# A change to a kernel

A Trainium2 kernel in raw Bass. Each change is traced through the code before it is run; then its result is given, and at the end why.

## The inputs

From the reference program:

~~~python
D_MODEL = 1024
BATCH = 1
SEQ = 512
DEPTH = 1
DEC_BATCH = 8
DEC_SEQ = 1
PAST_LEN = 4096
PAGE_SIZE = 128
N_HEADS_A = 4
DK_A = 128
DV_A = 256
MLSTM_CHUNK = 128
D_B = 1024
N_GROUPS_B = 4
DG_B = D_B // N_GROUPS_B
CHUNK_B = 128
D_FF = 2816
CONV_W = 3
EPS = 1e-6
P_IN = 2 * N_HEADS_A * DK_A + 2 * N_HEADS_A * DV_A + 2 * N_HEADS_A + 2 * D_B + 2 * D_MODEL
kernel_name = "hybrid_mlstm_gmlp_convffn_step"
_drawn_inputs = setup_inputs
def setup_inputs(seed: int = 0) -> dict:
    key = jax.random.key(seed)
    ks = jax.random.split(key, 24)
    nrm = jax.random.normal
    f32 = jnp.float32
    inp = {}
    inp['x_prompt'] = nrm(ks[0], (BATCH, SEQ, D_MODEL), f32)
    inp['x_sample'] = nrm(ks[1], (DEC_BATCH, DEC_SEQ, D_MODEL), f32)
    inp['state_mlstm_C'] = 0.5 * nrm(ks[2], (DEPTH, DEC_BATCH, N_HEADS_A, DV_A, DK_A), f32)
    inp['state_mlstm_n'] = 0.5 * nrm(ks[3], (DEPTH, DEC_BATCH, N_HEADS_A, DK_A), f32)
    inp['state_mlstm_m'] = nrm(ks[4], (DEPTH, DEC_BATCH, N_HEADS_A), f32)
    inp['state_ffn_conv'] = nrm(ks[5], (DEPTH, DEC_BATCH, CONV_W - 1, 2 * D_FF), f32)
    inp['w_in'] = nrm(ks[6], (DEPTH, D_MODEL, P_IN), f32) * D_MODEL ** -0.5
    inp['b_igate'] = -1.0 + 0.1 * nrm(ks[7], (DEPTH, N_HEADS_A), f32)
    inp['b_fgate'] = 3.0 + 0.1 * nrm(ks[8], (DEPTH, N_HEADS_A), f32)
    inp['g_norm1'] = 1.0 + 0.05 * nrm(ks[9], (DEPTH, D_MODEL), f32)
    inp['g_vnorm'] = 1.0 + 0.05 * nrm(ks[10], (DEPTH, D_B), f32)
    inp['w_spatial'] = 0.5 * nrm(ks[11], (DEPTH, N_GROUPS_B, CHUNK_B, CHUNK_B), f32) * CHUNK_B ** -0.5
    inp['b_spatial'] = 1.0 + 0.1 * nrm(ks[12], (DEPTH, N_GROUPS_B, CHUNK_B), f32)
    inp['w_branch_a'] = nrm(ks[13], (DEPTH, N_HEADS_A * DV_A, D_MODEL), f32) * (N_HEADS_A * DV_A) ** -0.5
    inp['w_branch_b'] = nrm(ks[14], (DEPTH, D_B, D_MODEL), f32) * D_B ** -0.5
    inp['w_out'] = nrm(ks[15], (DEPTH, D_MODEL, D_MODEL), f32) * D_MODEL ** -0.5
    inp['g_norm2'] = 1.0 + 0.05 * nrm(ks[16], (DEPTH, D_MODEL), f32)
    inp['w_up'] = nrm(ks[17], (DEPTH, D_MODEL, 2 * D_FF), f32) * D_MODEL ** -0.5
    inp['conv_w'] = nrm(ks[18], (DEPTH, CONV_W, 2 * D_FF), f32) * CONV_W ** -0.5
    inp['conv_b'] = 0.02 * nrm(ks[19], (DEPTH, 2 * D_FF), f32)
    inp['w_down'] = nrm(ks[20], (DEPTH, D_FF, D_MODEL), f32) * D_FF ** -0.5
    inp['g_final'] = 1.0 + 0.05 * nrm(ks[21], (D_MODEL,), f32)
    return inp
def setup_inputs(seed=0):
    import zlib
    import numpy as np
    out = dict(_drawn_inputs(seed))
    spreads = {}
    factors = {'conv_b': 4.364}
    for name, (base, spread) in spreads.items():
        noise = np.random.default_rng([zlib.crc32(name.encode()), seed]).standard_normal(out[name].shape)
        drawn = base * np.exp(spread * noise) if base else spread * noise
        out[name] = __import__('jax').numpy.asarray(drawn.astype(out[name].dtype))
    for name, factor in factors.items():
        out[name] = (out[name] * factor).astype(out[name].dtype)
    return out
~~~

## The kernel

This version passes the check below. Parts that the changes do not touch are left out, as marked.

~~~python
from contextlib import ExitStack
import concourse.bass as bass
from concourse import mybir
F32 = mybir.dt.float32
F32R = mybir.dt.float32r
ALU = mybir.AluOpType
ACT = mybir.ActivationFunctionType
AX_X = mybir.AxisListType.X
P = 128
D_MODEL, SEQ, NB = 1024, 512, 8
NH, DK, DV = 4, 128, 256
NG, D_FF, CONV_W = 4, 2816, 3
EPS = 1e-6
TOK = SEQ + NB
HALF = TOK // 2
KT = D_MODEL // P
NC = SEQ // P
FT = D_FF // P
# ... lines 19 to 26 left out
S_V = S_K + NH
S_O = S_V + 8
S_BY = S_O + 8
S_AY = S_BY + 16
S_WO = S_AY + 16
S_UP = S_WO + 8
S_DN = S_UP + 2 * FT
DN_CUTS = (0, 8, 15, 22)
N_SLOTS = S_DN + 3 * KT
PARTS = (slice(0, 280), slice(280, TOK))
Y_DVE = (5, 6)
CH = 120
XN_AT = ((), (), (), (), (0, 1), (2, 3), (4, 5), (6, 7))
# ... lines 40 to 45 stand in the diff
class At:
    def __init__(self, c, i=None, s=0):
        self.c, self.i, self.s = c, i, s
    def __call__(self, extra=0):
        return self.c + extra if self.i is None else self.i * self.s + (self.c + extra)
    def half(self, extra=0):
        return self.c // 2 + extra if self.i is None else self.i * (self.s // 2) + (self.c // 2 + extra)
    def plus(self, k):
        return At(self.c + k, self.i, self.s)
def hybrid_layer(nc, ins, outs):
    with ExitStack() as ctx:
# ... lines 57 to 59 left out
        assert fence is not None
        def at(name, shape, offset, dt=F32):
            return nc.alloc_sbuf_tensor_at(name, shape, dt, offset=base + offset)
        def sb(name, shape, dt=F32):
            return ctx.enter_context(nc.sbuf_tensor(name, shape, dt))
        def sem(name):
            return ctx.enter_context(nc.semaphore(name))
        XB = KT * TOK * 4
        xh = at("xh", [P, KT, TOK], 0, F32R)
        xl = at("xl", [P, KT, TOK], XB, F32R)
# ... lines 70 to 80 left out
        mh = at("mh", [P, KT, TOK], 2 * XB, F32R)
        ml = at("ml", [P, KT, TOK], 3 * XB, F32R)
# ... lines 83 to 92 left out
        hah = at("hah", [P, KT, TOK], 4 * XB, F32R)
        hal = at("hal", [P, KT, TOK], 5 * XB, F32R)
# ... lines 95 to 109 left out
        M0 = 6 * XB
        x0 = at("x0", [P, KT, TOK], M0)
        c_ring = at("c_ring", [P, 4, KT, DK], M0)
        merged = at("merged", [P, KT, TOK], M0)
        x1 = at("x1", [P, KT, TOK], M0)
        Q0 = 7 * XB
        qT = at("qT", [P, NH, TOK], Q0)
        k_tok = at("k_tok", [P, NC, NH, DK], Q0 + 8320)
        v_tok = at("v_tok", [P, NC, NH, DVA], Q0 + 16512)
        sd = at("sd", [P, NH, NC, P], Q0 + 32960)
        G0 = Q0 + 16512
# ... lines 121 to 125 left out
        g3 = at("g3", [P, SEQ], G0 + 10336)
        lfe = at("lfe", [NH, TOK], G0 + 12384)
        nmm = at("nmm", [NH, SEQ], G0 + 14464)
        ghi = at("ghi", [32 + NH, TOK], G0 + 14464)
# ... lines 130 to 135 stand in the diff
        raw = [raw_pair[:, t, :] for t in range(2)]
        whi = [at(f"whi{t}", [P, KT * P], R0 + 8192 + 4096 * t, F32R) for t in range(2)]
        wlo = [at(f"wlo{t}", [P, KT * P], R0 + 16384 + 4096 * t, F32R) for t in range(2)]
        assert R0 + 24576 == ARENA
# ... lines 140 to 144 left out
        assert sp_place is not None
# ... lines 146 to 151 left out
        assert ftmp_place is not None
        ftmp = [nc.alloc_sbuf_tensor_at(f"ftmp{t}", [P, TOK], F32, offset=ftmp_at + 2080 * t) for t in range(2)]
        rbcf = ftmp[0]
        rows = [at("row0", [P, ROWB], 4 * XB), at("row1", [P, ROWB], 4 * XB + 4160), row2,
# ... lines 156 to 158 left out
        assert stage is not None
        def st(name, shape, offset):
            return nc.alloc_sbuf_tensor_at(name, shape, F32, offset=stage_at + offset)
        acct = st("acct", [P, NC, P], 0)
        sqt = st("sqt", [P, NC, P], 2048)
        vst = [st(f"vst{t}", [P, NC, P], 2048 * t) for t in range(2)]
        wq = st("wq", [P, SEQ], 0)
        kv = st("kv", [P, KT, DK], 0)
        hn = [st(f"hn{t}", [P, DV], 1024 * t) for t in range(2)]
        sc = st("sc", [P, NB, 4 * NH], 4096)
        wv = st("wv", [P, NB, KT], 4608)
        wvq = st("wvq", [P, NB, KT], 4864)
        def spare(name, offset):
            return nc.alloc_sbuf_tensor_at(name, [P, P], F32, offset=sp_at + offset)
# ... lines 173 to 178 stand in the diff
        w00 = sb("w00", [P, NG])
        gb = sb("gb", [NH, 2])
        eps = sb("eps", [P, 1])
        unused = sb("unused", [P, 1])
# ... lines 183 to 199 left out
        nd = sb("nd", [P, 2, 3])
        out_ps = [ctx.enter_context(nc.psum_tensor(f"out{t}", [P, 2, 512], F32)) for t in range(2)]
        trp = [ctx.enter_context(nc.psum_tensor(f"trp{t}", [P, NC, P], F32)) for t in range(2)]
        aux = ctx.enter_context(nc.psum_tensor("aux", [P, 2, 512], F32))
# ... lines 204 to 209 stand in the diff
            return slice(W_CUTS[q] * P, W_CUTS[q + 1] * P)
        scratch = nc.dram_tensor("scratch", (NB, ROW), F32).ap()
        maxima = nc.dram_tensor("maxima", (NH, SEQ), F32).ap()
        s_x = [sem(f"x_loaded{k}") for k in range(KT)]
# ... lines 214 to 235 left out
        s_xh = sem("x_hi")
        s_xn = sem("x_lo")
        w_loaded = [sem(f"w_loaded{t}") for t in range(2)]
        w_hi = sem("w_hi")
        w_lo = sem("w_lo")
        done = sem("slots_done")
        evac = [sem(f"bank_emptied{t}") for t in range(2)]
# ... lines 243 to 279 left out
        s_unit = sem("unit_products_done")
        s_st = sem("state_ready")
        s_rd = sem("unit_denominator")
        s_ht = sem("unit_transposed")
        s_p = sem("ha_product")
        s_hah = sem("ha_hi")
        s_hal = sem("ha_lo")
        s_ms = sem("merged_sum")
# ... lines 288 to 293 stand in the diff
        s_acc = sem("norm2_sums")
        s_ss2 = sem("norm2_broadcast")
        s_std2 = sem("norm2_std")
        s_ffl = sem("ffn_consts_loaded")
        s_scv = sem("sample_conv_ready")
# ... lines 299 to 325 left out
        def evacuated(eng, n):
            eng.wait_ge(evac[n.c % 2], n.half(2))
        block = ctx.enter_context(nc.Block())
        @block.sync
        def _(sp):
            def load(n, src, width=KT * P):
                p = n.c % 2
                if n.c >= 2:
                    sp.wait_ge(w_lo, n(-1))
                sp.dma_start(raw[p][:, 0:width], src).then_inc(w_loaded[p], 16)
            def load_slots(first, last):
                with sp.Fori(0, (last - first) // 2) as i:
                    for t in range(2):
                        n = At(first + t, i, 2)
                        load(n, wp[n()])
                if (last - first) % 2:
                    load(At(last - 1), wp[last - 1])
            wp = ins["w_slots"]
            def first_load(q):
                sp.dma_start(raw_pair[:, :, piece(q)], wp[1:3, :, piece(q)].rearrange("t p c -> p t c")).then_inc(s_fw[q], 16)
            def load_x(k):
                sp.dma_start(x0[:, k, :], ins["x_all"][:, k, :]).then_inc(s_x[k], 16)
            sp.dma_start(gains[:, :, :], ins["gains"]).then_inc(s_g, 16)
# ... lines 349 to 352 left out
            for t in range(2):
                sp.dma_start(raw[t][:, piece(2)], wp[1 + t][:, piece(2)]).then_inc(w_loaded[t], 16)
            for k in range(5, KT):
                load_x(k)
            sp.dma_start(gb[:, :], ins["gate_b"]).then_inc(s_const, 16)
            load(At(S_GATE), wp[0])
            load_slots(3, S_K)
            sp.wait_ge(s_xn, KT)
            for b in range(4):
                sp.dma_start(c_ring[:, b, :, :], ins["C_state"][b]).then_inc(s_cl[b], 16)
                load(At(S_K + b), wp[S_K + b])
            load_slots(S_V, S_O)
            sp.wait_ge(s_scr, 16)
            sp.dma_start(sc[:, :, :], scratch[:, ROWB:ROW].unsqueeze(0).broadcast_to([P, NB, 4 * NH])).then_inc(s_scal, 16)
            def load_row(b):
                sp.dma_start(rows[b % 4][:, :], scratch[b:b + 1, 0:ROWB].broadcast_to([P, ROWB])).then_inc(s_bc[b % 4], 16)
            for b in range(3):
                load_row(b)
                load(At(S_O + b), wp[S_O + b])
            sp.wait_ge(tr_done, B_UNIT)
            load_row(3)
            load(At(S_O + 3), wp[S_O + 3])
            for b in range(NB):
                t = b % 4
                sp.wait_ge(s_cn, b + 2)
                sp.dma_start(outs["C_sample"][b], c_ring[:, t, :, :]).then_inc(s_cs[t], 16)
                load(At(S_O + 4 + b), wp[S_O + 4 + b])
                if b + 4 < NB:
# ... lines 381 to 387 stand in the diff
                    load(At(S_DN + s, i, 6), ins["w_dn"][i * 2 + s // 3, :, a * P:b * P], (b - a) * P)
            def store_y(a, j0, j1):
                sp.dma_start(outs["y"][:, j0:j1, PARTS[a]], y[:, j0:j1, PARTS[a]]).then_inc(s_yout, 16)
            sp.wait_ge(s_y, Y_DVE[0])
            store_y(0, 0, Y_DVE[0])
            sp.wait_ge(s_yp, KT - Y_DVE[0])
            store_y(0, Y_DVE[0], KT)
            for j0, j1 in ((0, 1), (1, 3), (3, 5), (5, Y_DVE[1])):
                sp.wait_ge(s_y, Y_DVE[0] + j1)
                store_y(1, j0, j1)
            sp.wait_ge(s_yout, 16 * 8)
        @block.scalar
        def _(act):
            def A(out, in_, func=ACT.Copy, **kw_):
                return act.activation(out, in_, func, **kw_)
            def split(n, width=KT * P):
                p = n.c % 2
                act.wait_ge(w_loaded[p], n.half(1) * 16)
                if n.c >= 2:
                    act.wait_ge(done, n())
                A(whi[p][:, 0:width], raw[p][:, 0:width]).then_inc(w_hi, 1)
            def ready(n):
                act.wait_ge(done, n(2))
            def apart():
                act.wait_ge(done, 1)
            def both(t):
                return t.rearrange("p (a b) -> p a b", a=2)
            def out2(n):
                return out_ps[n.c % 2][:, :, 0:HALF]
# ... lines 417 to 420 left out
            for k in range(3):
                act.dma_start(x0[:, k, :], ins["x_all"][:, k, :]).then_inc(s_x[k], 16)
            act.wait_ge(s_init, 1)
            table_of_sqrt()
            def first_hi(t, q):
                if q < 2:
                    act.wait_ge(s_fw[q], 16)
                else:
                    act.wait_ge(w_loaded[t], 16)
                A(whi[t][:, piece(q)], raw[t][:, piece(q)]).then_inc(s_fh if q < 2 else w_hi, 1)
# ... lines 431 to 437 left out
            for k in range(KT):
                if k == 4:
                    act.wait_ge(w_loaded[0], 32)
                    act.wait_ge(done, At(S_GATE)())
                    A(gate_cols(whi[0]), gate_cols(raw[0])).then_inc(w_hi, 1)
                    A(both(ftmp[0][:, :]), out2(At(S_FIRST))).then_inc(evac[0], 1)
# ... lines 444 to 446 left out
            A(both(ftmp[1][:, :]), out2(At(S_FIRST + 1))).then_inc(evac[1], 1)
            act.wait_ge(s_ss1, 1)
            act.wait_ge(s_init, 1)
            A(both(rbc1[:, :]), aux[:, :, 0:HALF], ACT.Sqrt, bias=eps[:, :], scale=1.0 / D_MODEL).then_inc(s_std, 1)
            ready(At(S_GATE))
            A(both(glo[:, :]), out_ps[0][GW:GW + 32 + NH, :, 0:HALF])
            A(both(ghi[:, :]), out_ps[0][0:32 + NH, :, 0:HALF]).then_inc(evac[0], 1)
            def normed_hi(k):
                act.wait_ge(s_xr, k + 1)
                A(xh[:, k, :], x0[:, k, :], scale=gains[:, 0, k:k + 1]).then_inc(s_xh, 1)
            def vb_gelu(j):
# ... lines 458 to 463 left out
                A(ftmp[j % 2][:, :], ftmp[j % 2][:, :], ACT.Gelu_apprx_tanh).then_inc(s_vbg, 1)
# ... lines 465 to 481 left out
            def q_step(j):
# ... lines 483 to 485 left out
                A(both(qT[:, j, :]), out2(n)).then_inc(evac[n.c % 2], 1)
# ... lines 487 to 493 left out
            def u_step(i, t, first=False):
# ... lines 495 to 504 left out
                A(both(ftmp[t][:, :]), out2(n), ACT.Gelu_apprx_tanh).then_inc(evac[n.c % 2], 1)
                apart()
                act.wait_ge(s_hbp, i * 2 + (t + 1))
                A(hbh[:, j, 0:SEQ], ftmp[t][:, 0:SEQ]).then_inc(s_hbh, 1)
# ... lines 509 to 529 left out
            for h in range(NH):
# ... lines 531 to 540 left out
                A(both(ftmp[h % 2][:, :]), out2(n), scale=DK ** -0.5).then_inc(evac[n.c % 2], 1)
# ... lines 542 to 546 left out
            def v_step(i, t, first=False):
# ... lines 548 to 557 left out
                A(both(ftmp[t][:, :]), out2(n)).then_inc(evac[n.c % 2], 1)
# ... lines 559 to 569 left out
            def o_step(i, t):
# ... lines 571 to 581 left out
                A(both(so[:, b, :]), out2(n), ACT.Sigmoid).then_inc(evac[n.c % 2], 1)
            with act.Fori(0, 2) as i:
# ... lines 584 to 586 left out
            A(hah[:, :, SEQ:TOK], so[:, :, SEQ:TOK]).then_inc(s_hah, 1)
            with act.Fori(0, NC) as c:
                for t in range(4):
# ... lines 590 to 593 left out
                    split(n.plus(2))
                    if t % 2 == 0:
                        ready(n)
                        if t == 0:
                            act.wait_ge(s_hal, 1)
                        A(both(ftmp[t // 2][:, :]), out2(n), ACT.Sigmoid).then_inc(evac[n.c % 2], 1)
                    apart()
# ... lines 601 to 614 stand in the diff
                    split(n.plus(2))
                    apart()
                    act.wait_ge(s_x1, i * 2 + (t + 1))
                    A(x2h[:, i * 2 + t, :], x1[:, i * 2 + t, :], scale=gains[:, 2, bass.ds(i * 2 + t, 1)]).then_inc(s_x2h, 1)
            def up_step(i, first=False, last=False):
                for t in range(2):
                    width = (DN_CUTS[t + 1] - DN_CUTS[t]) * P if last else KT * P
                    n = At(S_UP + t, i, 2)
                    if first and t == 0:
                        act.wait_ge(s_ss2, 1)
                        A(both(rbc2[:, :]), aux[:, :, 0:HALF], ACT.Sqrt, bias=eps[:, :], scale=1.0 / D_MODEL)\
                            .then_inc(s_std2, 1)
                    split(n.plus(2), width)
                    apart()
# ... lines 629 to 642 left out
            def split_last():
                n = At(N_SLOTS - 1)
                act.wait_ge(w_loaded[n.c % 2], n.half(1) * 16)
                act.wait_ge(s_nc, 2 * FT)
                A(whi_last[:, :], raw[n.c % 2][:, 0:LAST]).then_inc(s_wh, 1)
# ... lines 648 to 687 left out
            A(nd[0:CH, 0, 0:2], out_ps[S_DN % 2][0:CH, :, 0], ACT.Sqrt, bias=eps[0:CH, :], scale=1.0 / D_MODEL).then_inc(s_stdf, 1)
# ... lines 689 to 695 left out
        def _(dve):
            TT, TS, STT = dve.tensor_tensor, dve.tensor_scalar, dve.scalar_tensor_tensor
            def low(n, width=KT * P):
                p = n.c % 2
                dve.wait_ge(w_hi, n(1))
                TT(wlo[p][:, 0:width], raw[p][:, 0:width], whi[p][:, 0:width].bitcast(F32), ALU.subtract)\
                    .then_inc(w_lo, 1)
            def ready(n):
                dve.wait_ge(done, n(2))
            def both(t):
                return t.rearrange("p (a b) -> p a b", a=2)
            def out2(n):
                return out_ps[n.c % 2][:, :, 0:HALF]
            dve.memset(eps[:, :], EPS).then_inc(done, 1)
            dve.memset(mrun[:, :], 0.0).then_inc(s_init, 1)
            dve.memset(ones[:, :], 1.0).then_inc(evac[0], 1)
            dve.memset(nd[:, :, :], 0.0).then_inc(evac[1], 1)
# ... lines 713 to 715 left out
            def first_low(t, q):
                if q < 2:
                    dve.wait_ge(s_fh, 2 * q + t + 1)
                else:
                    dve.wait_ge(w_hi, t + 1)
                TT(wlo[t][:, piece(q)], raw[t][:, piece(q)], whi[t][:, piece(q)].bitcast(F32), ALU.subtract)\
                    .then_inc(s_fl if q < 2 else w_lo, 1)
            dve.wait_ge(s_g, 16)
            for k in range(KT):
                dve.wait_ge(s_xuh, k + 1)
                STT(xul[:, k, :], x0[:, k, :], gains[:, 0, k:k + 1], xuh[:, k, :].bitcast(F32),
                    ALU.mult, ALU.subtract).then_inc(s_xu, 1)
# ... lines 728 to 732 left out
            for k in range(2, KT):
                if k == 4:
                    dve.wait_ge(w_hi, At(S_GATE)(1))
                    TT(gate_cols(whi[0], 1), gate_cols(raw[0]), gate_cols(whi[0]).bitcast(F32), ALU.subtract)\
                        .then_inc(w_lo, 1)
# ... lines 738 to 745 left out
            def normed_low(k):
                dve.wait_ge(s_xh, k + 1)
                STT(xl[:, k, :], x0[:, k, :], gains[:, 0, k:k + 1], xh[:, k, :].bitcast(F32),
                    ALU.mult, ALU.subtract).then_inc(s_xn, 1)
            def scaled_vb(j):
# ... lines 751 to 754 left out
                TT(both(ftmp[j % 2][:, :]), out2(n), both(rbc1[:, :]), ALU.mult).then_inc(evac[n.c % 2], 1)
# ... lines 756 to 786 left out
            def gate_outputs():
# ... lines 788 to 791 left out
                last = mmax[:, :].rearrange("h (c t) -> h c t", c=NC)[:, :, P - 1]
# ... lines 793 to 840 left out
            def v_stage(i, t):
                cols = bass.ds(i * 2 * P + t * P, P) if not isinstance(i, int) else slice((i * 2 + t) * P, (i * 2 + t + 1) * P)
# ... lines 843 to 845 left out
            def u_step(i, t, last=False):
# ... lines 847 to 860 left out
                TT(hbl[:, j, 0:SEQ], ftmp[t][:, 0:SEQ], hbh[:, j, 0:SEQ].bitcast(F32), ALU.subtract).then_inc(s_hbl, 1)
# ... lines 862 to 882 left out
            TT(hbl[:, :, SEQ:TOK], us[:, :, :], hbh[:, :, SEQ:TOK].bitcast(F32), ALU.subtract).then_inc(s_hbl, 1)
# ... lines 884 to 977 left out
            TT(hal[:, :, SEQ:TOK], so[:, :, SEQ:TOK], hah[:, :, SEQ:TOK].bitcast(F32), ALU.subtract).then_inc(s_hal, 1)
            with dve.Fori(0, NC) as c:
                for t in range(4):
# ... lines 981 to 988 left out
                    dve.wait_ge(s_unit, c * 4 + (t + 1))
                    STT(state[:, t, :], state[:, t, :], decay[:, c, t:t + 1], aux[:, 0, 0:DVA], ALU.mult, ALU.add)\
                        .then_inc(s_st, 1)
                    low(n.plus(2))
                    dve.wait_ge(s_ht, c * 4 + (t + 1))
                    part = (slice(None), slice(2 * t, 2 * t + 2), bass.ds(c * P, P))
                    TT(so[part], so[part], aux[:, 1, 0:DV].rearrange("p (a b) -> p a b", a=2), ALU.mult).then_inc(s_p, 1)
                    if t % 2 == 1:
                        ready(n)
                        evacuated(dve, n.plus(-1))
                        for r in range(4):
                            dve.wait_ge(s_cs[r], 32)
                        TT(both(merged[:, c * 2 + t // 2, :]), both(ftmp[t // 2][:, :]), out2(n), ALU.mult)\
# ... lines 1002 to 1018 stand in the diff
                    n = At(S_WO + t, i, 2)
                    j = i * 2 + t
                    ready(n)
                    TT(both(x1[:, j, :]), out2(n), both(xres[:, j, :]), ALU.add).then_inc(evac[n.c % 2], 1)
                    dve.drain()
                    dve.nop().then_inc(s_x1, 1)
                    low(n.plus(2))
                    dve.wait_ge(s_x2h, i * 2 + (t + 1))
                    STT(x2l[:, j, :], x1[:, j, :], gains[:, 2, bass.ds(j, 1)], x2h[:, j, :].bitcast(F32),
                        ALU.mult, ALU.subtract).then_inc(s_x2, 1)
            def hidden_low(i):
                dve.wait_ge(s_ah, i + 1)
                TT(actl[:, i, :], silu[:, :], acth[:, i, :].bitcast(F32), ALU.subtract).then_inc(s_al, 1)
            def up_step(i, first=False, last=False):
                for t in range(2):
# ... lines 1034 to 1045 left out
                    TT(both(up[t][:, 2:2 + TOK]), out2(n), both(rbc2[:, :]), ALU.mult).then_inc(evac[n.c % 2], 1)
# ... lines 1047 to 1071 left out
            def dn_tile(i, t, last=False):
# ... lines 1073 to 1078 left out
                dve.wait_ge(done, At(S_DN + 3 * t + 2, i, 6)(2))
                bank = (S_DN + t) % 2
                o = out_ps[bank][:, :, 0:HALF]
                TT(both(x1[:, j, :]), o, both(x1[:, j, :]), ALU.add).then_inc(evac[bank], 1)
# ... lines 1083 to 1085 left out
                TT(acc[:, :], acc[:, :], sqa[:, :], ALU.add).then_inc(s_accf, 1)
# ... lines 1087 to 1109 left out
            TT(sqa[:, PARTS[0]], sqa[:, PARTS[0]], acc[:, PARTS[0]], ALU.add).then_inc(s_sqs, 1)
# ... lines 1111 to 1118 left out
        def _(pool):
# ... lines 1120 to 1129 left out
            pool.wait_ge(done, At(S_VB + 2)(2))
# ... lines 1131 to 1133 left out
            pool.dma_start(ws[:, :, :], ins["w_sT"]).then_inc(s_ws, 16)
            pool.dma_start(gvrow[:, :], ins["g_vrow"].broadcast_to([P, D_MODEL])).then_inc(s_cp, 16)
            pool.dma_start(bs[:, :, :].rearrange("p g t -> p (g t)"), ins["b_s"].broadcast_to([P, NG * P])).then_inc(s_cp, 16)
            pool.dma_start(w00[:, :], ins["w_s00"].broadcast_to([P, NG])).then_inc(s_cp, 16)
# ... lines 1138 to 1140 left out
            def squares(jt, t):
                pool.wait_ge(tre[t], jt.half(2))
# ... lines 1143 to 1158 left out
            pool.tensor_tensor(acct[:, :, :], acct[:, :, :], sqt[:, :, :], ALU.add).then_inc(s_vss, 1)
# ... lines 1160 to 1164 left out
            pool.dma_start(n_s[:, :], ins["n_state"]).then_inc(s_ss, 16)
            pool.dma_start(srt[:, 2, :], ins["m_state"]).then_inc(s_ss, 16)
# ... lines 1167 to 1187 left out
            def stage_unit(c, t, first=False):
                if not (first and t < 2):
                    pool.wait_ge(s_unit, c * 4 + (t - 1))
                span = bass.ds(c * P, P) if not isinstance(c, int) else slice(c * P, (c + 1) * P)
                pool.tensor_copy(sds[t % 2][:, :], sd[:, t, c, :])
                pool.tensor_copy(qs[t % 2][:, :], qT[:, t, span])
                pool.tensor_tensor(kw[t % 2][:, :], k_tok[:, c, t, :], wlast[:, c, t:t + 1].broadcast_to([P, P]), ALU.mult)\
                    .then_inc(s_stg, 1)
            for t in range(4):
                stage_unit(0, t, True)
# ... lines 1198 to 1207 stand in the diff
            pool.wait_ge(s_ffl, 32)
            pool.dma_start(outs["conv_old"], cst[:, :, 1, :]).then_inc(s_out, 16)
            wb = lambda k: cwb[:, :, k:k + 1].broadcast_to([P, 2 * FT, NB])
            pool.tensor_tensor(sconv[:, :, :], cst[:, :, 0, :], wb(0), ALU.mult)
            pool.tensor_tensor(sct[:, :, :], cst[:, :, 1, :], wb(1), ALU.mult)
            pool.drain()
            pool.tensor_tensor(sconv[:, :, :], sconv[:, :, :], wb(3), ALU.add)
            pool.drain()
            pool.tensor_tensor(sconv[:, :, :], sconv[:, :, :], sct[:, :, :], ALU.add).then_inc(s_scv, 1)
            pool.memset(acc[:, :], 0.0)
            pool.drain()
            for j in range(KT):
# ... lines 1220 to 1222 left out
                pool.tensor_tensor(acc[:, :], acc[:, :], sqa[:, :], ALU.add)
                pool.drain()
            pool.nop().then_inc(s_acc, 1)
            with pool.Fori(0, FT) as i:
# ... lines 1227 to 1240 left out
        def _(pe):
            def MM(*a, **k):
                return pe.matmul(*a, **k)
            def tile(n, hi, lo, k0=0, nk=KT, bank=None, use=None, start=True, stop=True, mid=None, mid_at=3, each=None, end=None):
                p = n.c % 2
                pe.wait_ge(w_lo, n(1))
                if start:
                    pe.wait_ge(evac[p if bank is None else bank], n.half(1) if use is None else use)
                o = out_ps[p if bank is None else bank]
                for k in range(nk):
                    if each is not None:
                        pe.wait_ge(each, k + 1)
                    w = slice(k * P, (k + 1) * P)
                    for wt, x in ((whi[p], hi), (whi[p], lo), (wlo[p], hi)):
                        for a in range(2):
                            m = MM(o[:, a, 0:HALF], wt[:, w], x[:, k0 + k, a * HALF:(a + 1) * HALF],
                                   start=start and k == 0 and wt is whi[p] and x is hi,
                                   stop=stop and k == nk - 1 and wt is wlo[p])
                    if k == mid_at and mid is not None:
                        mid()
                m.then_inc(done, 1)
                if end is not None:
                    end()
            def transposes(b, evn, vb=None):
# ... lines 1265 to 1268 left out
                pe.wait_ge(tre[b.c % 2], b.half(1))
# ... lines 1270 to 1279 left out
            pe.wait_ge(evac[0], 1)
            for _ in range(WARM):
                MM(aux[:, 0, 0:P], ones[:, :], ones[:, :], start=True, stop=True)
            def first_pair():
                def part(t, k, wt, x):
# ... lines 1285 to 1293 left out
                for t in range(2):
                    pe.wait_ge(evac[t], 1)
# ... lines 1296 to 1306 left out
                for t in range(2):
# ... lines 1308 to 1312 left out
                    m.then_inc(done, 1)
            def gate_tile():
                pe.wait_ge(w_lo, At(S_GATE)(1))
                pe.wait_ge(evac[0], At(S_GATE).half(1))
# ... lines 1317 to 1323 left out
                m.then_inc(done, 1)
# ... lines 1325 to 1331 left out
            def v_sums():
                pe.wait_ge(s_ssm, 1)
                MM(aux[:, 1, 80:88], ones[:, :], cq[:, :], start=True, stop=True).then_inc(s_ssk, 1)
# ... lines 1335 to 1338 left out
            def spatial(i, t):
                b = At(B_SP + t, i, 2)
                pe.wait_ge(s_vst, i * 2 + (t + 1))
                pe.wait_ge(tre[t], b.half(1))
# ... lines 1343 to 1345 left out
            def gate_columns():
# ... lines 1347 to 1351 left out
                MM(aux[0:NB, 1, 68:72], lf[:, SEQ:TOK], ident[0:NH, 0:NH], start=True, stop=True).then_inc(s_gcd, 1)
# ... lines 1353 to 1388 left out
            def unit_products(c, t, first=False):
                b = At(B_UNIT + t, c, 4)
                pe.wait_ge(s_stg, c * 4 + (t + 1))
                pe.wait_ge(tre[t % 2], b.half(1))
                pe.wait_ge(s_st, c * 4 + (t + 1))
                num = trp[t % 2][:, :, :].rearrange("p a b -> p (a b)")[:, 0:DVA]
                if not first:
                    MM(num, qs[t % 2][:, :], state[:, t, :], start=True, stop=False)
                MM(num, sds[t % 2][:, :], v_tok[:, c, t, :], start=first, stop=True).then_inc(s_num, 1)
                MM(aux[:, 0, 0:DVA], kw[t % 2][:, :], v_tok[:, c, t, :], start=True, stop=True).then_inc(s_unit, 1)
            def unit_transposes(c, t):
                b = At(B_UNIT + t, c, 4)
                pe.wait_ge(tre[t % 2], b.half(2))
# ... lines 1402 to 1405 left out
            def by_tile(c, t, first=False):
                xs = (xh, xl) if t % 2 == 0 else (hbh, hbl)
                tile(At(S_BY + t, c, 4), *xs, mid_at=1, mid=lambda: unit_products(c, t, first),
                     end=lambda: unit_transposes(c, t))
            for t in range(4):
                by_tile(0, t, True)
# ... lines 1412 to 1421 stand in the diff
                for t in range(2):
                    tile(At(S_WO + t, i, 2), mh, ml)
            def norm_sums(ready, count, signal):
                pe.wait_ge(ready, count)
                for a in range(2):
                    m = MM(aux[:, a, 0:HALF], ones[:, :], acc[:, a * HALF:(a + 1) * HALF], start=True, stop=True)
# ... lines 1428 to 1430 left out
            with pe.Fori(1, FT) as i:
                for t in range(2):
                    tile(At(S_UP + t, i, 2), x2h, x2l)
            def dn_pair(i, first=False, count=6):
                for s in range(count):
                    t, q = s // 3, s % 3
                    bank = (S_DN + t) % 2
                    n = At(S_DN + s, i, 6)
# ... lines 1439 to 1442 left out
            def first_sums():
                pe.wait_ge(s_sqs, 1)
                MM(aux[:, 0, PARTS[0]], ones[:, :], sqa[:, PARTS[0]], start=True, stop=True).then_inc(s_ssf, 1)
            def last_tile():
                c = N_SLOTS - 3
                bank = (S_DN + 1) % 2
                pe.wait_ge(evac[bank], At(S_DN + 1, 3, 2).half(1))
                for a, h in enumerate(PARTS):
                    for q in range(3):
                        if a == 0 and q < 2:
                            pe.wait_ge(w_lo, c + q + 1)
# ... lines 1454 to 1491 left out
def kernel(**inputs):
# ... lines 1493 to 1500 left out
    q0, k0, v0, o0 = 0, hk, 2 * hk, 2 * hk + hv
# ... lines 1502 to 1516 left out
    x_all = np.concatenate([a["x_prompt"][0], a["x_sample"][:, 0]], axis=0).T.reshape(KT, P, TOK)
    cols = lambda v: v.reshape(KT, P).T
# ... lines 1519 to 1532 left out
    feed, ins, outs = {}, {}, {}
    for name, v in arrays.items():
        v = np.ascontiguousarray(v)
        feed[f"in_{name}"] = v
        ins[name] = nc.dram_tensor(f"in_{name}", v.shape, mybir.dt.from_np(v.dtype), kind="ExternalInput").ap()
    for name, shape in _OUTS.items():
        outs[name] = nc.dram_tensor(f"out_{name}", shape, F32, kind="ExternalOutput").ap()
# ... lines 1540 to 1555 left out
~~~

## The check

Each version is built for the chip and then run in the instruction-level simulator with its race detector on. The run must end, and the outputs must be finite and agree with the reference within bounds. A version can fail by a data race, a semaphore race, a deadlock, NaN or inf, wrong values, a read of memory that it has not written, or a refusal by the build. The simulator fills memory that was never written with NaN and refuses most reads of bytes that still belong to an earlier tile.

## Change 1, to the kernel above

~~~diff
--- before.py
+++ after.py
@@ -40,6 +40,8 @@
 WARM = 10
 GW = 64
 W_CUTS = (0, 2, 4, 8)
+PLAIN = 4
+HW = KT * P // 2
 B_VB, B_SP, B_K, B_V, B_UNIT = 0, 8, 16, 20, 28
 ROWB = 2 * NH * DK
 ROW = ROWB + 4 * NH
@@ -130,6 +132,11 @@
         glo = at("glo", [32 + NH, TOK], G0 + 12384)
         assert Q0 + 41152 <= 165952
         xres = at("xres", [P, KT, TOK], Q0)
+        th = at("th", [P, 4, KT // 2, HALF], Q0, F32R)
+        tl = at("tl", [P, 4, KT // 2, HALF], Q0 + XB, F32R)
+        tf = at("tf", [P, 4, KT // 2, HALF], Q0 + XB)
+        wsum = at("wsum", [P, 4, HW], Q0 + 41152)
+        assert Q0 + 41152 + 16 * HW <= 165952
         acth = at("acth", [P, FT, TOK], Q0, F32R)
         R0 = 165952
         raw_pair = at("raw_pair", [P, 2, KT * P], R0)
@@ -173,6 +180,7 @@
         sds = [spare(f"sds{t}", 512 * t) for t in range(2)]
         qs = [spare(f"qs{t}", 1024 + 512 * t) for t in range(2)]
         kw = [spare(f"kw{t}", 2048 + 512 * t) for t in range(2)]
+        gtmp = st("gtmp", [P, 4, HALF], 0)
         acc = st("acc", [P, TOK], 0)
         sqa = st("sqa", [P, TOK], 2080)
         gains = sb("gains", [P, 4, KT])
@@ -204,6 +212,20 @@
         scale_copy = trp[0][:, :, :].rearrange("p a b -> p (a b)")[:, 0:2 * CH]
         def gate_cols(t, part=0):
             return t[:, :].rearrange("p (k m) -> p k m", k=KT)[:, :, part * GW:(part + 1) * GW]
+        class Pair:
+            def __init__(self, q):
+                self.q = q
+                self.n = [At(S_AY + 2 * PLAIN + 4 * q + t) for t in range(4)]
+                self.t0, self.t1 = self.n[0].c % 2, self.n[1].c % 2
+                self.j = PLAIN + 2 * q
+                self.a, self.d = (out_ps[self.t0][:, r, 0:HALF] for r in range(2))
+                self.b, self.c = (out_ps[self.t1][:, r, 0:HALF] for r in range(2))
+                r0, r1 = raw[self.t0], raw[self.t1]
+                self.a11, self.a12, self.a21, self.a22 = r0[:, 0:HW], r0[:, HW:], r1[:, 0:HW], r1[:, HW:]
+                self.factor = (self.a11, self.a22, self.a12, wsum[:, 1, :], wsum[:, 0, :], wsum[:, 2, :], wsum[:, 3, :])
+            def place(self, w, f):
+                return w[self.t0 if f % 4 < 2 else self.t1][:, (f % 2) * HW:(f % 2 + 1) * HW]
+        pairs_w = [Pair(q) for q in range((KT - PLAIN) // 2)]
         def vb_slot(j):
             return At(S_FIRST + j if j < 2 else S_VB + j)
         def piece(q):
@@ -288,6 +310,19 @@
         s_mh = sem("merged_hi")
         s_m = sem("merged_lo")
         s_xres = sem("residual_loaded")
+        s_bt = sem("x_combinations")
+        s_th = sem("x_combinations_hi")
+        s_tl = sem("x_combinations_lo")
+        s_sw = sem("weight_sums")
+        s_ch = sem("factor_hi")
+        s_pl = sem("factor_lo")
+        s_pd = sem("products_done")
+        s_pc = sem("product_copied")
+        s_u2 = sem("product_sums")
+        s_c2 = sem("second_gate_sums")
+        s_gs = sem("gate_sigmoids")
+        s_nh = sem("branch_half_hi")
+        s_nl = sem("branch_half_lo")
         s_x1 = sem("x1_ready")
         s_x2h = sem("x2_hi")
         s_x2 = sem("x2_lo")
@@ -381,7 +416,15 @@
                     load_row(b + 4)
                     sp.wait_ge(s_cs[t], 16)
                     sp.dma_start(c_ring[:, t, :, :], ins["C_state"][b + 4]).then_inc(s_cl[t], 16)
-            load_slots(S_O + 4 + NB, S_DN)
+            load_slots(S_O + 4 + NB, S_AY + 2 * PLAIN)
+            for pr in pairs_w:
+                n0, n1, n2, n3 = pr.n
+                load(n0, wp[n0.c])
+                load(n1, wp[n0.c + 2])
+                sp.wait_ge(s_pl, 7 * pr.q + 3)
+                sp.dma_start(raw[pr.t0][:, :], wp[n0.c + 1]).then_inc(w_loaded[pr.t0], 16)
+                sp.dma_start(raw[pr.t1][:, :], wp[n0.c + 3]).then_inc(w_loaded[pr.t1], 16)
+            load_slots(S_WO, S_DN)
             with sp.Fori(0, KT // 2) as i:
                 for s in range(6):
                     a, b = DN_CUTS[s % 3], DN_CUTS[s % 3 + 1]
@@ -601,14 +644,82 @@
                     act.wait_ge(s_p, c * 4 + (t + 2))
                     A(hah[:, 2 * t:2 * t + 2, bass.ds(c * P, P)], so[:, 2 * t:2 * t + 2, bass.ds(c * P, P)])\
                         .then_inc(s_hah, 1)
-            with act.Fori(0, KT) as i:
-                n = At(S_AY, i, 2)
-                split(n.plus(2))
+            def merged_hi(j):
+                act.wait_ge(s_ms, j + 1)
+                A(mh[:, j, :], merged[:, j, :]).then_inc(s_mh, 1)
+            def x_combination_hi(r):
+                act.wait_ge(s_bt, r + 1)
+                A(th[:, r, :, :], tf[:, r, :, :]).then_inc(s_th, 1)
+            def factor_hi(pr, f):
+                A(pr.place(whi, f), pr.factor[f]).then_inc(s_ch, 1)
+            def first_factors_hi(pr):
+                act.wait_ge(w_loaded[pr.t0], pr.n[0].half(1) * 16)
+                act.wait_ge(done, pr.n[0]())
+                factor_hi(pr, 0)
+                act.wait_ge(w_loaded[pr.t1], pr.n[1].half(1) * 16)
+                factor_hi(pr, 1)
+            def next_factors_hi(pr):
+                act.wait_ge(done, pr.n[1]())
+                factor_hi(pr, 2)
+                act.wait_ge(s_sw, 4 * pr.q + 4)
+                factor_hi(pr, 3)
+            def ay_plain(i):
+                n = At(S_AY + 2 * i)
+                last = i == PLAIN - 1
+                if last:
+                    first_factors_hi(pairs_w[0])
+                else:
+                    split(n.plus(2))
+                ready(n)
                 A(both(ftmp[0][:, :]), out2(n), ACT.Sigmoid).then_inc(evac[n.c % 2], 1)
-                split(n.plus(3))
-                apart()
-                act.wait_ge(s_ms, i + 1)
-                A(mh[:, i, :], merged[:, i, :]).then_inc(s_mh, 1)
+                if i == 1:
+                    x_combination_hi(0)
+                    x_combination_hi(1)
+                if last:
+                    next_factors_hi(pairs_w[0])
+                else:
+                    split(n.plus(3))
+                merged_hi(i)
+                if i == 1:
+                    x_combination_hi(2)
+                    x_combination_hi(3)
+            def ay_pair(pr):
+                q, (n0, n1, n2, n3) = pr.q, pr.n
+                act.wait_ge(s_pd, 6 * q + 1)
+                A(gtmp[:, 0, :], pr.a).then_inc(s_pc, 1)
+                factor_hi(pr, 4)
+                act.wait_ge(s_pd, 6 * q + 2)
+                factor_hi(pr, 5)
+                act.wait_ge(s_pd, 6 * q + 3)
+                factor_hi(pr, 6)
+                act.wait_ge(s_c2, 2 * q + 1)
+                A(ftmp[0][:, 0:HALF], ftmp[0][:, 0:HALF], ACT.Sigmoid).then_inc(s_gs, 1)
+                act.wait_ge(s_pd, 6 * q + 5)
+                A(gtmp[:, 1, :], pr.c).then_inc(s_pc, 1)
+                act.wait_ge(w_loaded[pr.t0], n2.half(1) * 16)
+                A(whi[pr.t0][:, 0:HW], raw[pr.t0][:, 0:HW]).then_inc(s_nh, 1)
+                act.wait_ge(s_pd, 6 * q + 6)
+                A(whi[pr.t0][:, HW:], raw[pr.t0][:, HW:]).then_inc(w_hi, 3)
+                act.wait_ge(s_c2, 2 * q + 2)
+                A(ftmp[1][:, :], ftmp[1][:, :], ACT.Sigmoid).then_inc(s_gs, 1)
+                split(n3)
+                evacuated(act, n1)
+                A(ftmp[0][:, HALF:TOK], ftmp[0][:, HALF:TOK], ACT.Sigmoid).then_inc(s_gs, 1)
+                last = pr is pairs_w[-1]
+                if last:
+                    split(At(S_WO))
+                else:
+                    first_factors_hi(pairs_w[q + 1])
+                merged_hi(pr.j)
+                if last:
+                    split(At(S_WO + 1))
+                else:
+                    next_factors_hi(pairs_w[q + 1])
+                merged_hi(pr.j + 1)
+            for i in range(PLAIN):
+                ay_plain(i)
+            for pr in pairs_w:
+                ay_pair(pr)
             with act.Fori(0, KT // 2) as i:
                 for t in range(2):
                     n = At(S_WO + t, i, 2)
@@ -1002,17 +1113,120 @@
                             .then_inc(evac[n.c % 2], 1)
                     dve.wait_ge(s_hah, c * 4 + (t + 2))
                     TT(hal[part], so[part], hah[part].bitcast(F32), ALU.subtract).then_inc(s_hal, 1)
-            with dve.Fori(0, KT) as i:
-                n = At(S_AY + 1, i, 2)
-                low(n.plus(1))
+            def x_sum(r, k0, h):
+                cols = slice(h * HALF, (h + 1) * HALF)
+                part = (slice(None), slice(k0, k0 + KT // 2), cols)
+                TT(tf[:, r, :, :], xh[part].bitcast(F32), xl[part].bitcast(F32), ALU.add)
+            def x_difference(r, r0, r1):
+                TT(tf[:, r, :, :], tf[:, r0, :, :], tf[:, r1, :, :], ALU.subtract).then_inc(s_bt, 1)
+            def x_combination_low(r):
+                dve.wait_ge(s_th, r + 1)
+                TT(tl[:, r, :, :], tf[:, r, :, :], th[:, r, :, :].bitcast(F32), ALU.subtract).then_inc(s_tl, 1)
+            def branch_gated(n, j, g):
                 ready(n)
+                TT(both(ftmp[g][:, :]), both(ftmp[g][:, :]), out2(n), ALU.mult).then_inc(evac[n.c % 2], 1)
+                dve.drain()
+                TT(merged[:, j, :], merged[:, j, :], ftmp[g][:, :], ALU.add).then_inc(s_ms, 1)
+            def merged_low(j):
+                dve.wait_ge(s_mh, j + 1)
+                TT(ml[:, j, :], merged[:, j, :], mh[:, j, :].bitcast(F32), ALU.subtract).then_inc(s_m, 1)
+            def factor_low(pr, f):
+                dve.wait_ge(s_ch, 7 * pr.q + f + 1)
+                TT(pr.place(wlo, f), pr.factor[f], pr.place(whi, f).bitcast(F32), ALU.subtract).then_inc(s_pl, 1)
+            def weight_sums(pr):
+                for n in pr.n[0:2]:
+                    dve.wait_ge(w_loaded[n.c % 2], n.half(1) * 16)
+                TT(wsum[:, 0, :], pr.a21, pr.a22, ALU.add).then_inc(s_sw, 1)
+                dve.drain()
+                TT(wsum[:, 1, :], wsum[:, 0, :], pr.a11, ALU.subtract).then_inc(s_sw, 1)
+                TT(wsum[:, 2, :], pr.a11, pr.a21, ALU.subtract).then_inc(s_sw, 1)
+                dve.drain()
+                TT(wsum[:, 3, :], pr.a12, wsum[:, 1, :], ALU.subtract).then_inc(s_sw, 1)
+            def ay_plain(i):
+                n = At(S_AY + 1 + 2 * i)
+                last = i == PLAIN - 1
+                if last:
+                    weight_sums(pairs_w[0])
+                    factor_low(pairs_w[0], 0)
+                    factor_low(pairs_w[0], 1)
+                else:
+                    low(n.plus(1))
+                if i == 0:
+                    x_sum(0, 0, 0)
+                    x_sum(1, 0, 1)
+                    x_sum(2, KT // 2, 1)
+                if i == 1:
+                    dve.drain()
+                    x_difference(2, 2, 0)
+                    dve.drain()
+                    x_difference(3, 3, 2)
+                if i == 2:
+                    x_combination_low(2)
+                    x_combination_low(3)
                 evacuated(dve, n.plus(-1))
-                TT(both(ftmp[0][:, :]), both(ftmp[0][:, :]), out2(n), ALU.mult).then_inc(evac[n.c % 2], 1)
+                branch_gated(n, i, 0)
+                if last:
+                    factor_low(pairs_w[0], 2)
+                    factor_low(pairs_w[0], 3)
+                else:
+                    low(n.plus(2))
+                merged_low(i)
+                if i == 0:
+                    x_sum(3, KT // 2, 0)
+                    dve.drain()
+                    x_difference(0, 1, 0)
+                    x_difference(1, 2, 1)
+                if i == 1:
+                    x_combination_low(0)
+                    x_combination_low(1)
+            def ay_pair(pr):
+                q, (n0, n1, n2, n3) = pr.q, pr.n
+                factor_low(pr, 4)
+                factor_low(pr, 5)
+                dve.wait_ge(s_pc, 2 * q + 1)
+                dve.wait_ge(s_pd, 6 * q + 3)
+                TT(ftmp[0][:, 0:HALF], gtmp[:, 0, :], pr.a, ALU.add).then_inc(s_c2, 1)
+                factor_low(pr, 6)
+                dve.wait_ge(s_pd, 6 * q + 4)
+                TT(gtmp[:, 2, :], gtmp[:, 0, :], pr.b, ALU.add).then_inc(s_u2, 1)
+                dve.wait_ge(s_pd, 6 * q + 5)
                 dve.drain()
-                TT(merged[:, i, :], merged[:, i, :], ftmp[0][:, :], ALU.add).then_inc(s_ms, 1)
-                low(n.plus(2))
-                dve.wait_ge(s_mh, i + 1)
-                TT(ml[:, i, :], merged[:, i, :], mh[:, i, :].bitcast(F32), ALU.subtract).then_inc(s_m, 1)
+                TT(gtmp[:, 3, :], gtmp[:, 2, :], pr.c, ALU.add).then_inc(s_u2, 1)
+                dve.wait_ge(s_nh, q + 1)
+                TT(wlo[pr.t0][:, 0:HW], raw[pr.t0][:, 0:HW], whi[pr.t0][:, 0:HW].bitcast(F32), ALU.subtract).then_inc(s_nl, 1)
+                dve.wait_ge(s_pd, 6 * q + 6)
+                TT(gtmp[:, 2, :], gtmp[:, 2, :], pr.b, ALU.add)
+                dve.drain()
+                TT(ftmp[1][:, 0:HALF], gtmp[:, 2, :], pr.d, ALU.add).then_inc(evac[pr.t0], 1)
+                dve.wait_ge(s_pc, 2 * q + 2)
+                TT(ftmp[1][:, HALF:TOK], gtmp[:, 2, :], gtmp[:, 1, :], ALU.add).then_inc(s_c2, 1)
+                dve.wait_ge(w_hi, n2(1))
+                TT(wlo[pr.t0][:, HW:], raw[pr.t0][:, HW:], whi[pr.t0][:, HW:].bitcast(F32), ALU.subtract).then_inc(w_lo, 3)
+                ready(n1)
+                TT(ftmp[0][:, HALF:TOK], gtmp[:, 3, :], pr.c, ALU.add).then_inc(evac[pr.t1], 1)
+                low(n3)
+                last = pr is pairs_w[-1]
+                dve.wait_ge(s_gs, 3 * q + 3)
+                branch_gated(n2, pr.j, 0)
+                if last:
+                    low(At(S_WO))
+                    merged_low(pr.j)
+                else:
+                    weight_sums(pairs_w[q + 1])
+                    factor_low(pairs_w[q + 1], 0)
+                    merged_low(pr.j)
+                    factor_low(pairs_w[q + 1], 1)
+                branch_gated(n3, pr.j + 1, 1)
+                if last:
+                    low(At(S_WO + 1))
+                else:
+                    factor_low(pairs_w[q + 1], 2)
+                    factor_low(pairs_w[q + 1], 3)
+                merged_low(pr.j + 1)
+            for i in range(PLAIN):
+                ay_plain(i)
+            for pr in pairs_w:
+                ay_pair(pr)
             dve.wait_ge(s_xres, 16)
             with dve.Fori(0, KT // 2) as i:
                 for t in range(2):
@@ -1198,10 +1412,10 @@
             with pool.Fori(1, NC) as c:
                 for t in range(4):
                     stage_unit(c, t)
-            pool.wait_ge(s_unit, NC * NH)
-            pool.dma_start(xres[:, :, :], ins["x_all"]).then_inc(s_xres, 16)
             pool.wait_ge(s_st, NC * NH + 1)
             pool.dma_start(outs["state"], state[:, :, :]).then_inc(s_out, 16)
+            pool.wait_ge(done, pairs_w[-1].n[1](2))
+            pool.dma_start(xres[:, :, :], ins["x_all"]).then_inc(s_xres, 16)
             pool.wait_ge(done, S_WO + 1)
             pool.dma_start(cst[:, :, :, :], ins["conv_state"]).then_inc(s_ffl, 16)
             pool.dma_start(cwb[:, :, :], ins["conv_wb"]).then_inc(s_ffl, 16)
@@ -1412,10 +1626,57 @@
             with pe.Fori(1, NC) as c:
                 for t in range(4):
                     by_tile(c, t)
-            with pe.Fori(0, KT) as i:
+            with pe.Fori(0, PLAIN) as i:
                 tile(At(S_AY, i, 2), xh, xl)
                 pe.wait_ge(s_hal, NC * NH + 1)
                 tile(At(S_AY + 1, i, 2), hah, hal)
+            def product(pr, f, o, x_hi, x_lo):
+                pe.wait_ge(s_pl, 7 * pr.q + f + 1)
+                wh, wl = pr.place(whi, f), pr.place(wlo, f)
+                for k in range(KT // 2):
+                    w = slice(k * P, (k + 1) * P)
+                    MM(o, wh[:, w], x_hi[:, k, :], start=k == 0, stop=False)
+                    MM(o, wh[:, w], x_lo[:, k, :], start=False, stop=False)
+                    m = MM(o, wl[:, w], x_hi[:, k, :], start=False, stop=k == KT // 2 - 1)
+                return m
+            def x_quarter(k, h):
+                part = (slice(None), slice(k * KT // 2, (k + 1) * KT // 2), slice(h * HALF, (h + 1) * HALF))
+                return xh[part], xl[part]
+            def x_combination(r):
+                return th[:, r, :, :], tl[:, r, :, :]
+            def gate_pair(pr):
+                q, (n0, n1, n2, n3) = pr.q, pr.n
+                pe.wait_ge(evac[pr.t0], n0.half(1))
+                product(pr, 0, pr.a, *x_quarter(0, 0)).then_inc(s_pd, 1)
+                pe.wait_ge(s_tl, 4)
+                product(pr, 1, pr.d, *x_combination(3)).then_inc(s_pd, 1)
+                pe.wait_ge(s_pc, 2 * q + 1)
+                product(pr, 2, pr.a, *x_quarter(1, 0)).then_inc(s_pd, 1)
+                pe.wait_ge(evac[pr.t1], n1.half(1))
+                product(pr, 3, pr.b, *x_combination(2)).then_inc(s_pd, 1)
+                product(pr, 4, pr.c, *x_combination(0)).then_inc(s_pd, 1)
+                pe.wait_ge(s_u2, 2 * q + 1)
+                product(pr, 5, pr.b, *x_combination(1)).then_inc(s_pd, 1)
+                pe.wait_ge(s_pc, 2 * q + 2)
+                pe.wait_ge(s_u2, 2 * q + 2)
+                product(pr, 6, pr.c, *x_quarter(1, 1)).then_inc(done, 2)
+            def branch_tile(pr):
+                n = pr.n[2]
+                pe.wait_ge(s_nl, pr.q + 1)
+                pe.wait_ge(evac[pr.t0], n.half(1))
+                for k in range(KT):
+                    if k == KT // 2:
+                        pe.wait_ge(w_lo, n(1))
+                    w = slice(k * P, (k + 1) * P)
+                    for wt, x in ((whi[pr.t0], hah), (whi[pr.t0], hal), (wlo[pr.t0], hah)):
+                        for a in range(2):
+                            m = MM(out_ps[pr.t0][:, a, 0:HALF], wt[:, w], x[:, k, a * HALF:(a + 1) * HALF],
+                                   start=k == 0 and wt is whi[pr.t0] and x is hah, stop=k == KT - 1 and wt is wlo[pr.t0])
+                m.then_inc(done, 1)
+            for pr in pairs_w:
+                gate_pair(pr)
+                branch_tile(pr)
+                tile(pr.n[3], hah, hal)
             tile(At(S_WO), mh, ml, each=s_m)
             tile(At(S_WO + 1), mh, ml)
             with pe.Fori(1, 4) as i:
~~~

### Trace

1. The diff, in order.
- Constants: `PLAIN = 4`, `HW = 512`.
- SBUF: `th` at Q0, `tl`/`tf` at Q0+XB, `wsum` at Q0+41152, `gtmp` in the stage area.
- `Pair`: slots n0..n3, four PSUM views, seven weight factors and their places in `whi`/`wlo`.
- 13 semaphores.
- SP: loads of the last 8 AY slots are reordered.
- ACT, DVE, PE: the AY loops are split into 4 plain tiles and 2 pairs.
- Pool: the `xres` load moves behind `done`, and `pool.wait_ge(s_unit, NC * NH)` goes.

2. Slot numbers. The lines giving S_K are left out. `load_slots(3, S_K)`, `load(At(S_GATE), wp[0])` and `w_loaded[0], 32` put the gate at slot 2. S_AY is then probably 57, S_WO 73. Only differences matter below: n0=65, n1=66, n2=67, n3=68, then 69..72; t0=1, t1=0.

3. Bytes. XB = 8·520·4 = 16640. `th` is 4·4·260·4 = 16640, exactly XB, and `tl` ends at Q0+33280. `wsum` runs from 116480+41152 = 157632 for 8192 bytes to 165824, below R0 = 165952. `gtmp` takes 4160 bytes and meets only earlier stage data that is dead by then (`hn` and 64 bytes of `sc` among it). Placement of the searched areas is left out.

4. Does `tf` overwrite a live `v_tok` or `sd`? The first `x_sum` follows `low(n.plus(1))`, slot S_AY+2. Its `split` waits `done >= S_AY+2`, and one eps increment precedes the slots, so slot S_AY has finished. The TensorE page says matmuls complete in program order, so the unit products are over; they waited `s_stg`, which covers pool's copies from `sd` and `qT`. Closed.

5. Slot counts. Before pair 0, `w_hi` and `w_lo` are 65. The pair adds 3 at n2 and 1 at n3: 68, 69. DVE waits `w_hi, n2(1)` = 68 and PE waits `w_lo` = 68. `done` is 66, then `then_inc(done, 2)` gives 68, which `split(n3)` waits for. The end is 70. Pair 1 ends at 73/73/74, as S_WO expects. Evac gets one increment per slot: n0 by ACT earlier neighbours, then DVE at `ftmp[1][:, 0:HALF]` for n0 and at `ftmp[0][:, HALF:TOK]` for n1.

6. Loads. `load(n0)` waits `w_lo` 64, `load(n1)` 65. n2 and n3 overwrite both raw buffers after `s_pl >= 7q+3`. Factors 0, 1, 2 are the only ones that read raw directly, and `weight_sums` precedes them on DVE's queue. ACT's read precedes each low. `w_loaded[1]` reaches 33 then 34 loads, matching `half(1)` of 65 and 67; bank 0 gets 34 and 35. Order of gate and branch: `wp[n0.c]`, `wp[n0.c + 2]` are gates, +1 and +3 branches. The next n0 waits 68, reached after both halves of n2 are lowered. Closed.

7. Weight places. f0,f1 fill `whi[t0]`; f2,f3 fill `whi[t1]`; f4,f5 reuse t0; f6 reuses t1's first half. ACT writes f4 after `s_pd` 6q+1, f5 after 6q+2, f6 after 6q+3: each product that read the place is complete. n2's first half waits 6q+5 and its second 6q+6; n3 waits `done`. Each `wlo` write follows its `s_ch`, `s_nh` or `w_hi`. Closed.

8. Arithmetic. tf0=B11, tf1=B12, tf2=B22, tf3=B21. The differences give T1=B12−B11, T3=B22−B12, T2=B22−T1, and tf3 = B21−T2, minus the usual T4. Weights: S1=a21+a22, S2=S1−a11, S3=a11−a21, S4=a12−S2. Products: P1=a11·B11, d=−P4, P2=a12·B21, P6=S2·T2, P5=S1·T1, P7=S3·T3, P3=S4·B22. Outputs: C11=P1+P2; C12=P1+P6+P5+P3; C21=P1+P6+P7+d; C22=P1+P6+P7+P5. All four are the Winograd forms, in `ftmp[0]` (tile j) and `ftmp[1]` (tile j+1).

9. Same-engine reads after writes on DVE, which the Vector page calls unsafe without a wait or a separating operation. `x_difference(0..1)` follows a drain, 2 and 3 each have one. `wsum` 0→1 and 1→3 have drains; factors 3 to 6 come back through ACT's `s_ch`. `gtmp[2]` is drained before each use, and `gtmp[3]` is separated by the later drain. `branch_gated` drains before the merged sum. In-place `tl` over `tf`: lows 0 and 1 come after difference 2 has read tf0. Closed.

10. PSUM. a and d are the two banks of `out_ps[t0]`, b and c those of t1. Product 2 overwrites a after `s_pc` 2q+1; product 5 overwrites b after `s_u2` 2q+1; product 6 overwrites c after both `s_pc` 2q+2 and `s_u2` 2q+2. Each DVE add has at most one PSUM input. n2 waits for the add that reads d. No TensorE write meets a reader.

11. Is anything else on bank c unordered? ACT has `act.wait_ge(s_pd, 6 * q + 5)` then `A(gtmp[:, 1, :], pr.c)`. DVE has the same wait, then `TT(gtmp[:, 3, :], gtmp[:, 2, :], pr.c, ALU.add)`. Nothing orders these two reads. The PSUM page counts two different engines reading one bank × quadrant as a collision on silicon. As memory accesses they are two reads of unchanged bytes, so no value depends on the order. Whether the simulator's detector counts read against read is not shown. This stays a risk.

12. Deadlock trace, pair 0. PE P1 → ACT copy → f4; PE P4 needs `s_tl` 4, raised in plain trip 2. PE P2 → f6 and C11; P6 needs bank t1 from plain trip 3. DVE lows 4, 5 need `s_pd` 1, 2 only. P5 → ACT copy, DVE `s_u2`; n2's load needs `s_pl` 3. P7, then P3 through f6. ACT's `s_c2` 2 follows `s_pd` 6. n2 and n3 then run; ACT builds f0, f1 of pair 1 after `done` 69, before `merged_hi(4)`, while DVE already released `s_ms`. The last pair: `split(At(S_WO))` waits `done` 73, slot 71; `low(At(S_WO))` then `merged_low(6)`; PE waits `each=s_m`. No cycle.

13. Gates. The sigmoids wait `s_c2` 2q+1, 2q+2 and `evacuated(act, n1)` = 35 (1 + slots 0,2..66). `branch_gated(n2)` waits `s_gs` 3q+3, covering both ftmp buffers. `gtmp[0]` of pair 1 is written after a product that needed pair 0's evacuations.

14. `xres` overlaps `th`: pool waits `done >= 72`, slots up to 70, every gate product. The removed `s_unit` wait is implied by that. Pool's later memset of `acc` over `gtmp` waits `done` 74, slot 72, whose tile waited for the final `gtmp[3]` read. `wsum` under `acth` is dead by the up phase. Closed.

15. Weighing. Counts, places, algebra and order all close. The riskiest new access is the paired read of `pr.c` by ACT and DVE; against overwriting it is closed by `pe.wait_ge(s_pc, 2 * q + 2)` with `pe.wait_ge(s_u2, 2 * q + 2)`, but not against a strict bank rule, which would make it a B. The unseen placement around `wsum` is a smaller risk. The forecast is a pass.

Verdict before the run: it passes the check (chance of passing: 70 in 100).

### Result

The version failed with a data race.

~~~text
PsumBankConflict: PSUM bank conflict (core 0): DVE READ(out0) and the earlier Activation READ(out0) both use PSUM bank 1, partitions 0-31, and nothing orders them: the earlier instruction is Activation instruction #351 and engine DVE is only synchronized with Activation instructions through #349.
Prior Instruction I-1355 : ACT Activation wait:S[products_done]>=5 out=[dt.float32@gtmp_145_set+260:[[1040, 128], [1, 260]]] in=[dt.float32@out0_set+512:[[1024, 128], [1, 260]], 0, 1, 0] func=ActivationFunctionType.Copy  update:S[product_copied]++1
Current Instruction I-2643 : DVE TensorTensor out=[dt.float32@gtmp_145_set+780:[[1040, 128], [1, 260]]] in=[dt.float32@gtmp_145_set+520:[[1040, 128], [1, 260]], dt.float32@out0_set+512:[[1024, 128], [1, 260]]] op=AluOpType.add  update:S[product_sums]++1
~~~

## Trying a fix

Step 11 named this pair: the Activation copy of `pr.c` and DVE's `gtmp[:, 3, :]` add both read `out0`, PSUM bank 1, after `products_done` 5. DVE must wait for the copy; `s_pc` at `2 * q + 2` says so, and the copy depends on no later DVE work.

~~~diff
--- before.py
+++ after.py
@@ -1192,4 +1192,5 @@
                 dve.wait_ge(s_pd, 6 * q + 5)
                 dve.drain()
+                dve.wait_ge(s_pc, 2 * q + 2)
                 TT(gtmp[:, 3, :], gtmp[:, 2, :], pr.c, ALU.add).then_inc(s_u2, 1)
                 dve.wait_ge(s_nh, q + 1)
~~~

The wait puts DVE's read of `pr.c` after the Activation copy in both pairs. The copy needs only `s_c2` at `2 * q + 1`, factor places and `s_pd` at `6 * q + 5`, none behind the new wait, so no cycle arises and no count changes. Banks a and b already have ordered readers. What remains is a later fault that this stop hid, in left-out placement or in accuracy. A pass is likely. Chance of passing: 85 in 100.

The patched version passed the check.

The run confirms that this one wait removes the conflict and that no later fault that the check can find was hidden behind it; the patched version was not run on a chip. The patch cures the fault: DVE's add can no longer meet ACT's copy. It only fixes the order of those two reads and leaves the rest of the change standing. The try's "DVE must wait for the copy" is too strict: the opposite order, with ACT's copy waiting for DVE's add through `s_u2`, would obey the bank rule too, though it was not run. The later `dve.wait_ge(s_pc, 2 * q + 2)` is now redundant. The printed code shows no second place to mend.

## Why change 1 failed

The deciding rule is on the Trainium skill's PSUM page: two engines that access one bank and quadrant at the same time collide, reads against reads included. Before the change, each accumulated tile in the AY loop had one reader. ACT read the gate tile and DVE read the branch tile, which lies in the other tensor, so the two engines had no bank in common there.

A chip would be harmed if the reads overlap (not run): the page reports status 1004 and mostly wrong data for colliding readers. Nothing orders these two, and one increment releases both.

The trace in hindsight. Step 11 found the exact pair, but then held that "no value depends on the order", which is false for PSUM: the page it cites says that colliding reads mostly return wrong data. It gave the page's rule rightly and left open only whether the simulator's detector counts read against read; the message shows that it does.

Step 15's "order all close" is false, because step 11 had just left this pair unordered, and the forecast of a pass was wrong with it. Its own remark holds that the `s_pc` and `s_u2` waits on PE close only the overwriting.

The smaller risk in step 15, the unseen placement around `wsum`, did not stop the patched version, which leaves it alone. The counts in steps 5, 6, 12 and 14 stand on recount, given the slot numbers that step 2 inferred past left-out lines.

To carry over. When a change lets two of TensorE, ScalarE and VectorE access one PSUM bank in the same quadrant, look for waits that order the two accesses themselves, directly or through other engines, even where both are reads; unchanged bytes do not excuse their absence, and a wait that only holds back TensorE's next write does not order two readers.
